# A change to a kernel

A Trainium2 kernel in raw Bass. Each change is traced through the code before it is run; then its result is given, and at the end why.

## The inputs

From the reference program:

~~~python
D_MODEL = 1024
BATCH = 1
SEQ = 256
DEPTH = 2
DEC_BATCH = 8
DEC_SEQ = 8
PAST_LEN = 1024
PAGE_SIZE = 128
N_EVEN = (DEPTH + 1) // 2
N_ODD = DEPTH // 2
D_A = D_MODEL // 2
DH_A = 64
H_A = D_A // DH_A
R_DECAY = 64
R_ICLR = 64
R_GATE = 128
A_PROJ = 3 * D_A + R_DECAY + R_ICLR + R_GATE
GN_EPS = 64e-5
D_B = D_MODEL // 2
H_B = 4
C_B = D_B // H_B
CHUNK = 128
D_C = D_MODEL // 2
H_C = 8
DH_C = D_C // H_C
CONV_W = 4
LRU_C = 8.0
D_D = D_MODEL // 2
H_D = 8
DH_D = D_D // H_D
DILATED = ((128, 1), (512, 4), (2048, 16))
WINDOW_MAX = 2048
ATT_BLOCK = 128
N_BUCKETS = 32
BUCKET_MAX_DIST = WINDOW_MAX
NEG_BIG = -1e30
N_GROUPS = 4
EXP_PER_GROUP = 4
N_EXPERTS = N_GROUPS * EXP_PER_GROUP
TOP_K_INNER = 2
D_EXPERT = 512
NORM_EPS = 1e-6
kernel_name = 'hybrid_rwkv7_gmlp_rglru_dilated_hmoe_step'
~~~

The reference program's inputs, by name, type and shape:

~~~text
x_prompt: float32 [1, 256, 1024]
x_sample: float32 [8, 8, 1024]
state_wkv: float32 [1, 8, 8, 64, 64]
state_shift: float32 [1, 8, 1792]
state_conv: float32 [1, 8, 3, 512]
state_rglru: float32 [1, 8, 512]
cache_k: float32 [1, 8, 1024, 8, 64]
cache_v: float32 [1, 8, 1024, 8, 64]
norm_mix: float32 [2, 1024]
norm_ffn: float32 [2, 1024]
norm_final: float32 [1024]
w_in_even: float32 [1, 1024, 2816]
w_out_even: float32 [1, 1024, 1024]
shift_mu: float32 [1, 1792]
decay_w0: float32 [1, 512]
decay_up: float32 [1, 64, 512]
iclr_a0: float32 [1, 512]
iclr_up: float32 [1, 64, 512]
gate_up: float32 [1, 128, 512]
key_k: float32 [1, 512]
key_a: float32 [1, 512]
bonus_r_k: float32 [1, 8, 64]
lnx_g: float32 [1, 512]
lnx_b: float32 [1, 512]
sgu_norm_g: float32 [1, 512]
sgu_norm_b: float32 [1, 512]
sgu_w: float32 [1, 4, 128, 128]
sgu_b: float32 [1, 4, 128]
w_in_odd: float32 [1, 1024, 2560]
w_out_odd: float32 [1, 1024, 1024]
conv_w: float32 [1, 4, 512]
conv_b: float32 [1, 512]
rgate_w: float32 [1, 8, 64, 64]
rgate_b: float32 [1, 512]
igate_w: float32 [1, 8, 64, 64]
igate_b: float32 [1, 512]
lru_lambda: float32 [1, 512]
rel_bias: float32 [32, 8]
router_group_w: float32 [2, 1024, 4]
router_group_b: float32 [2, 4]
router_expert_w: float32 [2, 1024, 16]
router_expert_b: float32 [2, 16]
exp_w_gate: float32 [2, 16, 1024, 512]
exp_w_up: float32 [2, 16, 1024, 512]
exp_w_down: float32 [2, 16, 512, 1024]
~~~

## The kernel

This version passes the check below. Parts that the changes do not touch are left out, as marked.

~~~python
from collections import namedtuple
from contextlib import ExitStack
import concourse.bass as bass
from concourse import mybir
F32 = mybir.dt.float32
F32R = mybir.dt.float32r
ALU = mybir.AluOpType
ACT = mybir.ActivationFunctionType
AX = mybir.AxisListType.X
P = 128
D = 1024
KT = D // P
# ... lines 13 to 18 left out
NE = 16
# ... lines 20 to 28 left out
MOE_CHUNKS = NE * EXPERT_CHUNKS
# ... lines 30 to 34 left out
AT_IN1 = AT_MOE0 + MOE_CHUNKS
AT_OUT1 = AT_IN1 + IN1_CHUNKS
AT_MOE1 = AT_OUT1 + OUT_CHUNKS
STREAM = AT_MOE1 + MOE_CHUNKS
# ... lines 39 to 50 left out
    at, out = 0, {}
# ... lines 52 to 83 left out
    return max(at for at in PHASES if at <= c)
# ... lines 85 to 101 left out
def decoder_layers(nc, ins, outs, stop=None):
    with ExitStack() as ctx:
# ... lines 104 to 106 left out
        def S(name):
            if name not in made:
                made[name] = ctx.enter_context(nc.semaphore(name))
            return made[name]
# ... lines 111 to 119 left out
        small = sb("small", [P, 380])
# ... lines 121 to 139 left out
        y_parts = overlay("y_parts", 20096, [P, 2, D], F32R)
# ... lines 141 to 163 left out
        lt = small[:, 0:60].rearrange("p (a b) -> p a b", a=3)
        ra = small[:, 60:120].rearrange("p (a b) -> p a b", a=3)
        rb = small[:, 120:180].rearrange("p (a b) -> p a b", a=3)
        rc = small[:, 180:240].rearrange("p (a b) -> p a b", a=3)
        rs = small[:, 288:324].rearrange("p (a b) -> p a b", a=12)
        eps_norm = small[:, 324:325]
        eps_gn = small[:, 325:326]
# ... lines 171 to 185 left out
        def heads_of(at, n=64, low=False):
            v = w_space[:, at:at + 8 * n] if low else arena[:, at:at + 8 * n]
            return v.rearrange("p (s t) -> p s t", s=8)
        def work_set(at, low=False):
# ... lines 190 to 204 left out
        w_end = small[:, 330:378].rearrange("p (a b) -> p a b", a=HT)
# ... lines 206 to 208 left out
        roots, rinv = small[:, 60:87], small[:, 87:114]
        gn_root, gn_rinv = small[:, 114:138], small[:, 138:162]
        mu_left, key_left, zero = small[:, 162:176], small[:, 176:180], small[:, 326:327]
        gates_rstd = state_flat[:, 192:243].rearrange("p (a b) -> p a b", a=3)
        gates_tok, rstd_tok = gates_rstd[:, :, 0:16], gates_rstd[:, :, 16:17]
        sums_sq = state_flat[:, 243:249].rearrange("p (h a) -> p h a", h=2)
        rms_base, rms_root = state_flat[:, 249:252], state_flat[:, 252:255]
# ... lines 216 to 250 left out
        def tile_product(eng, bank, slot, m, x_hi, x_lo, follow=False):
# ... lines 252 to 261 left out
        def norm_act(eng, i, split, ready=None, between=None):
# ... lines 263 to 271 left out
        def norm_root(eng, i):
            eng.wait_ge(S("norm_ms"), i + 1)
            eng.activation(s_root, ps[:, 2 if i == 2 else 0, 0:T], ACT.Sqrt, bias=eps_norm, scale=1.0 / D).then_inc(S("norm_root"), 1)
# ... lines 275 to 305 left out
        def dense_products(eng, at):
# ... lines 307 to 326 left out
            def down(c, e, it=None):
                eng.wait_ge(S("hid_lo_made"), e + 1 + (0 if it is None else it))
                for half in range(2):
                    chunk_ready(c + half, it)
                    for m in range(HT):
                        if half and (e + 1) % NE:
                            eng.wait_ge(S("down_added"), 2 * HT * e + m + 1 + (0 if it is None else 2 * HT * it))
                        elif half:
                            eng.wait_ge(S("final_added"), KT * (e // NE) + m + 1)
                        mm = half_product(eng, 4 + m, W_RING + (c - at + half) % 2, m, hid_hi, hid_lo, 0, True, True)
                        mm.then_inc(S("tile_done"), 1)
            return gate, up, down
# ... lines 339 to 379 left out
        def moe_pe(eng, layer, at, rest=lambda begun: None):
# ... lines 381 to 406 left out
        def dense_pe(eng, layer, at):
            ni, e0 = 1 + 2 * layer, NE * layer
            gate, up, down = dense_products(eng, at)
# ... lines 410 to 426 left out
            with eng.Fori(0, NE - 1) as it:
                gate(at + 4, e0 + 1, it)
                down(at + 6, e0, it)
                up(at + 8, e0 + 1, it)
            down(at + MOE_CHUNKS - 2, e0 + NE - 1)
            if layer:
                eng.wait_ge(S("final_added"), 2 * KT)
                for n in range(2):
                    for i in range(3):
                        turn_rows(eng, i, n, True).then_inc(S("rows_done"), 1)
            for name, n in (("turned_route", 4), ("gathered", 8), ("hid_turned", NE), ("moved", 32)):
                eng.sem_inc(S(name), n)
        def moe_act(eng, layer, at):
            first, second = HALF_BANKS[layer]
            if layer:
                tensor_did(eng, "s_out3")
                eng.activation(small[:, 327:328], eps_norm, ACT.Sqrt)
# ... lines 444 to 448 left out
            def squared(n):
                a, b = TOKEN_TILES[n % 3]
                eng.wait_ge(S("x_turned"), 6 * layer + n + 1)
                eng.activation(tok_lo[n // 3][0:b - a, n % 3, :], ps[0:b - a, first[n % 3], :], ACT.Square, accum_out=sums_sq[0:b - a, n // 3, n % 3:n % 3 + 1])\
                   .then_inc(S("squared"), 1)
# ... lines 454 to 457 left out
            for n in range(3):
                squared(n)
# ... lines 460 to 468 left out
            for n in range(3, 6):
                squared(n)
            eng.wait_ge(S("rms_base"), layer + 1)
            for i, (a, b) in enumerate(TOKEN_TILES):
                eng.wait_ge(S("squared"), 6 * layer + 4 + i)
                eng.activation(rms_root[0:b - a, i:i + 1], sums_sq[0:b - a, 1, i:i + 1], ACT.Sqrt, bias=rms_base[0:b - a, i:i + 1], scale=1.0 / D)\
# ... lines 475 to 487 left out
        def dense_split_hi(eng, at, c, it=None):
# ... lines 489 to 492 left out
        def dense_split_lo(eng, at, c, it=None):
# ... lines 494 to 533 left out
        def front_dve(eng, layer, at, i):
# ... lines 535 to 540 left out
            elif i == HT + 1:
                for n in range(3):
                    token_low(eng, layer, n)
                eng.wait_ge(S("squared"), 6 * layer + 3)
                eng.tensor_scalar(rms_base, sums_sq[:, 0, :], 1.0 / D, 1e-6, ALU.mult, ALU.add).then_inc(S("rms_base"), 1)
# ... lines 546 to 553 left out
        def moe_dve(eng, layer, at):
# ... lines 555 to 562 left out
            next_reads(eng, eng.reciprocal(rstd_tok, rms_root.unsqueeze(2)))
            raw_tok, bias = ps[:, second[0], 0:60].rearrange("p (a b) -> p a b", a=3), ps[:, second[0], 64:84]
            eng.tensor_tensor(lt[:, 0:2, :], raw_tok[:, 0:2, :], rstd_tok[:, 0:2, :].broadcast_to((P, 2, 20)), ALU.mult)
            next_reads(eng, eng.tensor_tensor(lt[0:64, 2, :], raw_tok[0:64, 2, :], rstd_tok[0:64, 2, :].broadcast_to((64, 20)), ALU.mult))
# ... lines 567 to 633 left out
        def dense_dve(eng, layer, at):
# ... lines 635 to 652 left out
            def add_down(e, it=None, c=None):
                done = "down_added" if it is not None else "final_added"
                for m in range(2 * HT):
                    more = 0 if it is None else 2 * HT * it
                    eng.wait_ge(S("tile_done"), tile(at + MOE_CHUNKS - 2 if it is None else at + 6, m) + (0 if it is None else EXPERT_TILES * it))
# ... lines 658 to 690 left out
        flag = small[:, 378:379].bitcast(mybir.dt.int32)
        tok_hi = overlay("tok_hi", 0, [P, 3, D], F32R)
# ... lines 693 to 710 left out
        LAST_DOWN = AT_MOE0 + MOE_CHUNKS - 1
# ... lines 712 to 719 left out
        final_w, y_rows = overlay("final_w", 0, [P, D], F32)[:, :], overlay("y_rows", D, [P, 3, D], F32)[:, :, :]
        def turn_rows(eng, i, n, stop=False):
            a, b = TOKEN_TILES[i]
            for k in range(HT):
                mm = eng.matmul(ps[0:b - a, FINAL_BANK[i][n], P * k:P * k + P], xt[:, HT * n + k, a:b], ident, start=(k == 0),
                                stop=(stop and k == HT - 1), skip_group_check=True)
            return mm
        def expert_chunk(at, e):
            return at + (EXPERT_CHUNKS * e - 2 if e else 0)
        def sorted_pe(eng, layer, at):
# ... lines 730 to 752 left out
            def down(c, e, between=None, halves=(0, 1), at_k={}):
                hh, hl = hid_parts(layer, e)
                eng.wait_ge(S("hid_lo_made"), e0 + e + 1)
                for n in halves:
                    if e % 4 == 0 and 4 * layer + e // 4:
                        eng.wait_ge(S("y_kept"), 2 * (4 * layer + e // 4 - 1) + n + 1)
                    if c + n == LAST_DOWN:
                        eng.wait_ge(S("last_parts"), 2)
                    else:
                        eng.wait_ge(S("w_lo_made"), c + n + 1)
                    hi, lo = (v(W_SLOT[c + n]).rearrange("p (k n) -> p k n", k=4) for v in (hi_slot, lo_slot))
                    out = ps[:, DOWN_BANK + n, :]
                    for k in range(HT):
                        if (n, k) in at_k:
                            at_k[n, k]()
                        if c + n == LAST_DOWN and k == 2:
                            eng.wait_ge(S("w_lo_made"), AT_IN1 + 1)
                        eng.matmul(out, hh[:, k, :], hi[:, k, :], start=(e % 4 == 0 and k == 0), stop=False)
                        eng.matmul(out, hh[:, k, :], lo[:, k, :], start=False, stop=False)
                        mm = eng.matmul(out, hl[:, k, :], hi[:, k, :], start=False, stop=(e % 4 == 3 and k == HT - 1))
                    mm.then_inc(S("tile_done"), 4)
                    if n == 0 and between is not None:
                        between()
            def gather():
                def part(k, i):
                    a, b = TOKEN_TILES[i]
                    cols = slice(P * k, P * k + P)
                    eng.matmul(ps[:, k, :], tok_hi[0:b - a, i, cols], select_r[0:b - a, i, :], start=(i == 0), stop=False)
                    mm = eng.matmul(ps[:, k, :], tok_lo[k // HT][0:b - a, i, P * (k % HT):P * (k % HT) + P], select_r[0:b - a, i, :], start=False, stop=(i == 2))
                    if i == 2:
                        mm.then_inc(S("gathered"), 1)
                eng.wait_ge(S("tok_low"), 6 * layer + 6)
                for i in range(3):
                    eng.wait_ge(S("select_made"), 3 * layer + i + 1)
                    for k in range(HT):
                        part(k, i)
                for k in range(HT, KT):
                    for i in range(3):
                        part(k, i)
            def scatter(q, ks):
                for k in ks:
                    eng.wait_ge(S("y_kept"), 2 * (4 * layer + q) + k // 4 + 1)
                    if k >= 3 and q == 3:
                        eng.wait_ge(S("final_added"), KT * layer + k - 2)
                    elif k >= 3:
                        eng.wait_ge(S("down_added"), 2 * HT * e0 + 32 * q + 4 * (k - 2))
                    out = ps[:, MOVE_BANK + k % 3, 0:T]
                    eng.matmul(out, y_hi[:, P * k:P * k + P], slot_rows[q], start=True, stop=False)
                    eng.matmul(out, y_lo[:, P * k:P * k + P], slot_rows[q], start=False, stop=True).then_inc(S("moved"), 1)
            def place_rows(g):
                bank = ROUTE_BANK[g]
                eng.wait_ge(S("x_lo_made"), KT * layer + bank + 1)
                eng.wait_ge(S("gates_tok"), layer + 1)
                for i, (a, b) in enumerate(TOKEN_TILES):
                    eng.transpose(ps[:, bank, a:b], select[0:b - a, i, g, :], ident[0:b - a, 0:b - a])
                for i, (a, b) in enumerate(TOKEN_TILES):
                    mm = eng.matmul(ps[:, bank, T:PG], select[0:b - a, i, g, :], gates_rstd[0:b - a, i, :], start=(i == 0), stop=(i == 2))
                mm.then_inc(S("turned_route"), 1)
            gather()
            place_rows(0)
            for e in range(NE):
                q, i = e // 4, e % 4
                c = expert_chunk(at, e)
                if e0 + e:
                    eng.wait_ge(S("silu_made"), HT * (e0 + e))
                product(c, q, GATE_BANK, (lambda: turn(e - 1)) if e else None)
                late = layer == 0 and e == NE - 1
                if e:
                    down(c + 2, e - 1, halves=(0,) if late else (0, 1))
                if e0 + e:
                    eng.wait_ge(S("hid_made"), e0 + e)
                if e == 0:
                    eng.wait_ge(S("route_kept"), 4 * layer + 1)
                product(c + (4 if e else 2), q, UP_BANK, (lambda: place_rows(e + 1)) if e < 3 else None)
                if q and i < 3:
                    scatter(q - 1, SCATTERED[i + 1])
            if layer == 0:
                down(at + MOE_CHUNKS - 6, NE - 2, halves=(1,), at_k={(1, 2): lambda: turn(NE - 1)})
                def scatter_first():
                    eng.wait_ge(S("down_added"), 2 * HT * e0 + 96)
                    scatter(3, range(3))
                down(at + MOE_CHUNKS - 2, NE - 1, at_k={(1, 3): scatter_first})
                scatter(3, range(3, 6))
                eng.wait_ge(S("w_lo_made"), AT_IN1 + 1)
                for k in range(KT):
                    first_tiles(eng, k)
                    if k < 2:
                        scatter(3, (6 + k,))
            else:
                eng.wait_ge(S("down_added"), 2 * HT * e0 + 96)
                for i, n in ((0, 0), (0, 1), (1, 0)):
                    turn_rows(eng, i, n)
# ... lines 845 to 858 stand in the diff
            e0 = NE * layer
            def hid_split(e):
                eng.wait_ge(S("hid_turned"), e0 + e + 1)
                eng.activation(hid_parts(layer, e)[0], ps[:, TURN_BANK, :].rearrange("p (k n) -> p k n", k=HT), ACT.Copy).then_inc(S("hid_hi_made"), 1)
            def y_keep(q, half):
                c = expert_chunk(at, 4 * q + 4) + 2 if q < 3 else at + MOE_CHUNKS - 2
                eng.wait_ge(S("tile_done"), tiles_through(c + half))
                if q and half == 0:
                    eng.wait_ge(S("moved"), 32 * layer + 8 * q)
                eng.activation(y_hi[:, 512 * half:512 * half + 512], ps[:, DOWN_BANK + half, :], ACT.Copy).then_inc(S("y_hi_kept"), 1)
            def gathered_hi(k):
                eng.wait_ge(S("gathered"), KT * layer + k + 1)
                eng.activation(x_hi[k], ps[:, k, :], ACT.Identity, bias=zero, scale=par(f"norm_ffn{layer}", k)).then_inc(S("x_hi_made"), 1)
            def route_kept(g):
                eng.wait_ge(S("turned_route"), 4 * layer + g + 1)
                eng.activation(slot_rows[g], ps[:, ROUTE_BANK[g], 0:T], ACT.Copy)
                eng.activation(slot_gates[:, g, :], ps[:, ROUTE_BANK[g], T:PG], ACT.Copy).then_inc(S("route_kept"), 1)
            split_hi(eng, at + 2)
            group_exp(eng, layer)
            for k in range(4):
                gathered_hi(k)
            pair_exp(eng, layer)
            for k in range(4, KT):
                gathered_hi(k)
            route_kept(0)
            split_hi(eng, at + 3)
            for e in range(NE):
                q, i = e // 4, e % 4
                c = expert_chunk(at, e)
                if e:
                    hid_split(e - 1)
                last = at + MOE_CHUNKS
                todo = [n for n in range(c + 4, c + (10 if e else 8)) if n < last]
                if layer == 0 and e == NE - 1:
                    todo[3] = AT_IN1
                for n in todo[0:1]:
                    split_hi(eng, n)
                eng.wait_ge(S("tile_done"), tiles_through(c + 1))
                if i == 0:
                    eng.wait_ge(S("route_kept"), 4 * layer + q + 1)
                eng.activation(h_tok_hid, ps[:, GATE_BANK, :], ACT.Silu, scale=slot_gates[:, q, NE:NE + 1]).then_inc(S("silu_made"), HT)
                for n in todo[1:3]:
                    split_hi(eng, n)
                if q and i == 0:
                    y_keep(q - 1, 0)
                    y_keep(q - 1, 1)
                for n in todo[3:4]:
                    split_hi(eng, n)
                for n in todo[4:]:
                    split_hi(eng, n)
                if e < 3:
# ... lines 910 to 916 stand in the diff
                hi, raw_ = hi_slot(W_SLOT[LAST_DOWN]), raw_chunk(LAST_DOWN)
                eng.wait_ge(S(f"raw_loaded{RAW_SLOT[LAST_DOWN]}"), 16 * RAW_LOADS[LAST_DOWN])
                eng.wait_ge(S("tile_done"), tiles_through(LAST_DOWN - 2))
                eng.activation(last_half(hi, 0), last_half(raw_, 0), ACT.Copy).then_inc(S("last_parts"), 1)
                eng.activation(last_half(hi, 1), last_half(raw_, 1), ACT.Copy).then_inc(S("w_hi_made"), 1)
                y_keep(3, 0)
                mix1_raw_hi(eng, 0)
                y_keep(3, 1)
                for k in range(1, KT):
                    mix1_raw_hi(eng, k)
            for name, n in (("norm_sq", 4), ("norm_root", 1), ("norm_hi", 2), ("gates_ch", 1), ("gate_rows", NE)):
                eng.sem_inc(S(name), n)
        def sorted_dve(eng, layer, at):
            e0 = NE * layer
            def hid_split(e):
                eng.wait_ge(S("hid_hi_made"), e0 + e + 1)
                hi, lo = hid_parts(layer, e)
                eng.tensor_tensor(lo, ps[:, TURN_BANK, :].rearrange("p (k n) -> p k n", k=HT), hi, ALU.subtract).then_inc(S("hid_lo_made"), 1)
            def add(q, ks):
                for k in ks:
                    eng.wait_ge(S("moved"), 32 * layer + 8 * q + k + 1)
                    mm = eng.tensor_tensor(xt[:, k, :], xt[:, k, :], ps[:, MOVE_BANK + k % 3, 0:T], ALU.add)
                    if q < 3:
                        mm.then_inc(S("down_added"), 4)
                    else:
                        mm.then_inc(S("final_added"), 1)
            def y_keep_lo(q, half):
                eng.wait_ge(S("y_hi_kept"), 2 * (4 * layer + q) + half + 1)
                cols = slice(512 * half, 512 * half + 512)
                eng.tensor_tensor(y_lo[:, cols], ps[:, DOWN_BANK + half, :], y_hi[:, cols], ALU.subtract).then_inc(S("y_kept"), 1)
            def gathered_lo(k):
                eng.wait_ge(S("x_hi_made"), KT * layer + k + 1)
                eng.scalar_tensor_tensor(x_lo[k], ps[:, k, :], par(f"norm_ffn{layer}", k), x_hi[k], ALU.mult, ALU.subtract).then_inc(S("x_lo_made"), 1)
            eng.sem_inc(S("gated"), NE)
            expert_choice(eng, layer)
            for k in range(4):
                gathered_lo(k)
            expert_gates(eng, layer)
            eng.tensor_tensor(gates_tok, gates_tok, rstd_tok.broadcast_to((P, 3, 16)), ALU.mult).then_inc(S("gates_tok"), 1)
            for k in range(4, KT):
                gathered_lo(k)
            split_lo(eng, at + 2)
            split_lo(eng, at + 3)
            for e in range(NE):
                q, i = e // 4, e % 4
                c = expert_chunk(at, e)
                if e:
                    hid_split(e - 1)
                if q:
                    add(q - 1, SCATTERED[i])
                last = at + MOE_CHUNKS
                todo = [n for n in range(c + 4, c + (10 if e else 8)) if n < last]
                if layer == 0 and e == NE - 1:
                    todo[3:4] = []
                ahead = 5 if e else 2
                for n in todo[0:ahead][0:3]:
                    split_lo(eng, n)
                if q and i == 0:
                    y_keep_lo(q - 1, 0)
                    y_keep_lo(q - 1, 1)
                for n in todo[3:ahead]:
                    split_lo(eng, n)
                if e == NE - 1 and layer == 0:
                    eng.wait_ge(S("w_hi_made"), AT_IN1)
                    eng.tensor_tensor(lo_slot(W_SLOT[AT_IN1]), raw_chunk(AT_IN1), hi_slot(W_SLOT[AT_IN1]), ALU.subtract).then_inc(S("w_lo_made"), 1)
                if i == 0:
                    eng.wait_ge(S("route_kept"), 4 * layer + q + 1)
                eng.wait_ge(S("silu_made"), HT * (e0 + e + 1))
                eng.wait_ge(S("tile_done"), tiles_through(c + (3 if e == 0 else 4 if layer == 0 and e == NE - 1 else 5)))
                eng.scalar_tensor_tensor(h_tok_hid, h_tok_hid, slot_gates[:, q, e:e + 1], ps[:, UP_BANK, :], ALU.mult, ALU.mult).then_inc(S("hid_made"), 1)
                for n in todo[ahead:]:
                    split_lo(eng, n)
            hid_split(NE - 1)
            if layer == 0:
                hi, lo, raw_ = hi_slot(W_SLOT[LAST_DOWN]), lo_slot(W_SLOT[LAST_DOWN]), raw_chunk(LAST_DOWN)
                eng.wait_ge(S("last_parts"), 1)
                eng.tensor_tensor(last_half(lo, 0), last_half(raw_, 0), last_half(hi, 0), ALU.subtract).then_inc(S("last_parts"), 1)
                eng.wait_ge(S("w_hi_made"), AT_IN1 + 1)
                eng.tensor_tensor(last_half(lo, 1), last_half(raw_, 1), last_half(hi, 1), ALU.subtract).then_inc(S("w_lo_made"), 1)
                y_keep_lo(3, 0)
                add(3, range(3))
                mix1_raw_lo(eng, 0)
                y_keep_lo(3, 1)
                for k in range(3, KT):
                    add(3, (k,))
                    mix1_raw_lo(eng, k - 2)
                for k in range(KT - 2, KT):
                    mix1_raw_lo(eng, k)
            else:
                y_keep_lo(3, 0)
                y_keep_lo(3, 1)
                eng.sem_inc(S("final_added"), KT)
            eng.sem_inc(S("down_added"), 32)
            for name, n in (("norm_rstd", 1), ("norm_h", KT), ("norm_lo", 2)):
                eng.sem_inc(S(name), n)
        sq_left = [overlay(f"sq_left{n}", 6144 - LOW + 512 * n, [P, 512], F32)[:, :] for n in range(6)]
        def final_rows(n):
            a, b = TOKEN_TILES[n % 3]
            return b - a, ps[0:b - a, FINAL_BANK[n % 3][n // 3], :], y_rows[0:b - a, n % 3, 512 * (n // 3):512 * (n // 3) + 512]
        def final_act(eng):
            def root(i):
                m = final_rows(i)[0]
                eng.wait_ge(S("rms_base"), 3)
# ... lines 1020 to 1051 stand in the diff
                if i % 2 == 0:
                    eng.wait_ge(S("w_lo_made"), c + 1)
                if i >= 8:
                    eng.wait_ge(S(f"{n}_taken"), i - 7)
                mm = tile_product(eng, i % 8, W_SLOT[c], i % 2, h_hi, h_lo)
                mm.then_inc(S("tile_done"), 1)
        def out_proj_act(eng, at, done=0):
            for c in range(done, OUT_CHUNKS):
                split_hi(eng, at + c)
        def out_proj_dve(eng, n, at, done=0):
            for c in range(done, 2):
                split_lo(eng, at + c)
            for i in range(KT):
                eng.wait_ge(S("tile_done"), tile(at, i))
                eng.tensor_tensor(xt[:, i, :], xt[:, i, :], ps[:, i, 0:T], ALU.add).then_inc(S(f"{n}_taken"), 1)
                if i in (1, 3):
                    split_lo(eng, at + 2 + i // 2)
                front_dve(eng, 1, AT_MOE1, i)
        R_T, K_T, V_T = xs[:, 0:4, :], xs[:, 4:8, :], xs[:, 8:12, :]
        flat = lambda v: v.rearrange("p a b -> p (a b)")
        def prompt_sample(v, lead=0):
            return v[:, 0:TP], v[:, TP:T].rearrange("p (b s) -> p b s", b=NB)
        IN0_BANK = [n % 4 for n in range(2 * IN0_CHUNKS)]
        MIXED = [sum(i < A_TILES for i in IN0_ORDER[:n + 1]) for n in range(2 * IN0_CHUNKS)]
        K_MIXED, R_MIXED, V_MIXED = 6, 10, 14
        SPANS = ((0, 0), (P, 0), (T - P, 64))
        def mix0_act(eng):
            eng.wait_ge(S("constants_set"), 2)
            for q in range(4):
                eng.wait_ge(S(f"x_loaded{q // 2}"), 16)
                eng.activation(squares(0)[:, 2 * q:2 * q + 2, :], xt[:, 2 * q:2 * q + 2, :], ACT.Square).then_inc(S("norm_sq"), 1)
            split_hi(eng, AT_IN0)
            norm_root(eng, 0)
            split_hi(eng, AT_IN0 + 1)
            norm_split_hi(eng, 0)
            eng.wait_ge(S("small_loaded"), 16 * 7)
            eng.wait_ge(S("mix0_vector"), MIX0_VECTOR["left_made"])
            def lora_in():
                eng.wait_ge(S("shift_mixed"), 1)
                eng.activation(xs[0:64, 12, :], xs[0:64, 12, :], ACT.Tanh).then_inc(S("lora_in"), 1)
            def gate_in():
                eng.wait_ge(S("shift_mixed"), 2)
                eng.activation(xs[:, 13, :], xs[:, 13, :], ACT.Sigmoid).then_inc(S("lora_in"), 1)
            def sgu_squares():
                eng.wait_ge(S("mix0_vector"), MIX0_VECTOR["sgu_centred"])
                eng.activation(sq_gv, gv, ACT.Square).then_inc(S("sgu_sq"), 1)
            def decay():
                for j in range(HT):
                    eng.wait_ge(S("lora_done"), j + 1)
                    eng.activation(s1[:, j, :], ps[:, 4 + j, 0:T], ACT.Sigmoid, bias=par("decay_w0", j)).then_inc(S("decay_sig"), 1)
            def iclr():
                for j in range(HT):
                    eng.wait_ge(S("lora_done"), HT + j + 1)
                    eng.activation(s4[:, j, :], ps[:, 4 + j, 0:T], ACT.Sigmoid, bias=par("iclr_a0", j)).then_inc(S("iclr_made"), 1)
            def key_squares():
                for j in range(HT):
                    eng.wait_ge(S("shift_mixed"), K_MIXED - HT + j + 1)
                    eng.activation(s6[:, j, :], K_T[:, j, :], ACT.Square, scale=par("key_k", j)).then_inc(S("kk_sq"), 1)
            def key_factor():
                eng.wait_ge(S("iclr_made"), HT)
                for j in range(HT):
                    eng.activation(s5[:, j, :], s4[:, j, :], ACT.Identity, bias=key_left[:, j:j + 1], scale=par("key_a", j)).then_inc(S("key_factor"), 1)
            def roots_made():
                eng.wait_ge(S("mix0_vector"), MIX0_VECTOR["roots_in"])
                eng.activation(roots, roots, ACT.Sqrt).then_inc(S("roots_made"), 1)
            def decays(i):
                eng.wait_ge(S("mix0_vector"), MIX0_VECTOR["log_prev"])
                to, src, scale = ((s3, s2, -0.6065306597126334), (s1, s1, -0.6065306597126334), (s2, s2, 0.6065306597126334))[i]
                eng.activation(to, src, ACT.Exp, scale=scale).then_inc(S("decays_made"), 1)
            def vn_shifted():
                eng.wait_ge(S("mix0_vector"), MIX0_VECTOR["vn_scaled"])
                for j in range(HT):
                    eng.activation(gv[:, j, :], gv[:, j, :], ACT.Identity, bias=par("sgu_b", j)).then_inc(S("vn_made"), 1)
            def vn_rows():
                for i in range(3):
                    eng.wait_ge(S("vn_turned"), i + 1)
                    n = P if i < 2 else TS
                    eng.activation(vn_tok[0:n, i, :], ps[0:n, 5 + i, :], ACT.Copy).then_inc(S("vn_tok_made"), 1)
            def bonus_kept():
                eng.wait_ge(S("mix0_vector"), MIX0_VECTOR["reads_made"])
# ... lines 1132 to 1173 left out
            eng.activation(gn_root, ps[:, 0, 0:24], ACT.Sqrt, bias=eps_gn, scale=1.0 / 64).then_inc(S("gn_root"), 1)
# ... lines 1175 to 1177 left out
        def mix0_dve(eng):
            eng.memset(small[:, 0:60], 0.0).then_inc(S("constants_set"), 1)
            eng.memset(zero, 0.0)
            eng.memset(eps_norm, 1e-6)
# ... lines 1182 to 1493 left out
        def wkv_pe(eng):
# ... lines 1495 to 1516 left out
            def turn_rows(bank, high, low):
                for j in range(HT):
                    eng.transpose(ps[:, bank, P * j:P * j + P], high[:, j, T - P:T], ident)
                for j in range(HT):
                    mm = eng.transpose(ps[0:TS, bank, P * j:P * j + P], low[:, j, TP:T], ident)
                mm.then_inc(S("wkv_product2"), 1)
# ... lines 1523 to 1672 left out
            turn_rows(7, V_T, V_T)
# ... lines 1674 to 1693 left out
            turn_rows(5, K_T, s4)
# ... lines 1695 to 1993 left out
        def mix1_act(eng):
            eng.activation(small[:, 327:328], eps_norm, ACT.Sqrt)
# ... lines 1996 to 2093 left out
            eng.activation(lru_m, lru_m, ACT.Sqrt, scale=0.25).then_inc(S("mix1_scalar"), 1)
# ... lines 2095 to 2543 left out
                out1_rows(eng, i, (0, 1, 2, 3), False, True).then_inc(S("tile_done"), 1)
            for i in range(HT, KT):
                out1_rows(eng, i, range(KT), True, True).then_inc(S("tile_done"), 1)
                front_pe(eng, 1, i)
        def out1_rows(eng, i, ks, start, stop):
            c = AT_OUT1 + i // 2
            if i == 2 and not stop:
                vector_did(eng, "out_lo")
            else:
                eng.wait_ge(S("w_lo_made"), c + 1)
            hi, lo = (v(W_SLOT[c]).rearrange("p (m k n) -> p m k n", m=2, k=KT) for v in (hi_slot, lo_slot))
            out = ps[:, i, 0:T]
            for k in ks:
                y_hi_, y_lo_ = (attn_hi[:, k - HT, :], attn_lo[:, k - HT, :]) if k >= HT else (h_hi[:, k, :], h_lo[:, k, :])
                eng.matmul(out, hi[:, i % 2, k, :], y_hi_, start=(start and k == ks[0]), stop=False)
                eng.matmul(out, hi[:, i % 2, k, :], y_lo_, start=False, stop=False)
                mm = eng.matmul(out, lo[:, i % 2, k, :], y_hi_, start=False, stop=(stop and k == ks[-1]))
            return mm
        def mix1_pool(eng):
            eng.wait_ge(S("bias_loaded"), 64)
            eng.wait_ge(S("norm_lo"), 6)
            for h in range(8):
                eng.tensor_tensor(bias_p[:, h, :], bias_p[:, h, :], count_p, ALU.add)
            eng.tensor_tensor(bias_s, bias_s, count_s, ALU.add).then_inc(S("biases_made"), 1)
        @block.sync
        def _(eng):
            for q in range(2):
                eng.dma_start(xt[:, 4 * q:4 * q + 4, :], ins["x"][:, 4 * q:4 * q + 4, :]).then_inc(S(f"x_loaded{q}"), 16)
            eng.dma_start(consts[:, 0:2 * P], ins["consts"][:, 0:2 * P]).then_inc(S("norm_loaded"), 16)
            eng.dma_start(params[:, :], ins["params"]).then_inc(S("norm_loaded"), 16)
            for c in range(2):
                load_chunk(eng, c)
            for to, name in ((router[:, :, :, :], "router"), (shift0, "shift0"), (lora, "lora"), (sw, "sgu_w"), (sw8, "sgu_w8")):
                eng.dma_start(to, ins[name]).then_inc(S("small_loaded"), 16)
            eng.dma_start(consts[:, 2 * P:NCONST], ins["consts"][:, 2 * P:NCONST]).then_inc(S("small_loaded"), 16)
            eng.dma_start(sbias, ins["sgu_bias"].broadcast_to((P, HT, T))).then_inc(S("small_loaded"), 16)
            for c in range(2, RAW_RING):
                load_chunk(eng, c)
            eng.dma_start(swkv, ins["wkv0"]).then_inc(S("wkv0_loaded"), 16)
            for c in range(RAW_RING, AT_MOE0 + RAW_RING):
                load_chunk(eng, c)
            eng.wait_ge(S("out0_taken"), 1)
            eng.wait_ge(S("states_stored"), 32)
            for c in range(AT_MOE0 + RAW_RING, AT_IN1 + RAW_RING):
                load_chunk(eng, c)
            eng.wait_ge(S("tile_done"), tiles_through(AT_IN1 - 1))
            eng.wait_ge(S("w_lo_made"), AT_IN1 + 1)
            for to, name in ((lru_w, "lru_gates"), (conv0, "conv0"), (lru0, "lru0")):
                eng.dma_start(to, ins[name]).then_inc(S("lru_loaded"), 16)
            for to, name in ((bias_p, "bias_prompt"), (bias_s, "bias_sample")):
                eng.dma_start(to, ins[name]).then_inc(S("bias_loaded"), 16)
            for n in KV_LOADS[0:4]:
                load_kv(eng, n)
            for to, name in ((count_p, "count_prompt"), (count_s, "count_sample")):
                eng.dma_start(to, ins[name]).then_inc(S("bias_loaded"), 16)
            load_chunk(eng, AT_IN1 + RAW_RING)
            for n in KV_LOADS[4:6]:
                load_kv(eng, n)
            for c in range(AT_IN1 + RAW_RING + 1, AT_IN1 + 9):
                load_chunk(eng, c)
            for n in KV_LOADS[6:10]:
                load_kv(eng, n)
            load_chunk(eng, AT_IN1 + 9)
            for n in KV_LOADS[10:14]:
                load_kv(eng, n)
            load_chunk(eng, AT_OUT1 + 2)
            for n in KV_LOADS[14:18]:
                load_kv(eng, n)
            load_chunk(eng, AT_OUT1)
            for n in KV_LOADS[18:26]:
                load_kv(eng, n)
            load_chunk(eng, AT_OUT1 + 1)
            for n in KV_LOADS[26:]:
                load_kv(eng, n)
            for c in range(AT_OUT1 + RAW_RING, AT_MOE1 + RAW_RING):
                load_chunk(eng, c)
            eng.wait_ge(S("out1_taken"), 1)
            for c in range(AT_MOE1 + RAW_RING, STREAM):
                load_chunk(eng, c)
            for name, n in (("gathered", 2 * KT), ("route_kept", 8), ("gated", 2 * NE)):
                eng.wait_ge(S(name), n)
            eng.dma_start(final_w, ins["final_w"].broadcast_to((P, D))).then_inc(S("final_w_loaded"), 16)
            for i, (a, b) in enumerate(TOKEN_TILES):
                eng.wait_ge(S("y_scaled"), i + 1)
                eng.wait_ge(S("y_second"), i + 1)
                eng.dma_start(outs["y"][0:b - a, i, :], y_rows[0:b - a, i, :]).then_inc(S("y_stored"), 16)
            eng.wait_ge(S("y_stored"), 48)
        @block.scalar
        def _(eng):
            mix0_act(eng)
            out_proj_act(eng, AT_OUT0, 2)
            moe_act(eng, 0, AT_MOE0)
            mix1_act(eng)
            out_proj_act(eng, AT_OUT1, 2)
            moe_act(eng, 1, AT_MOE1)
            final_act(eng)
        @block.vector
        def _(eng):
            mix0_dve(eng)
            moe_dve(eng, 0, AT_MOE0)
            mix1_dve(eng)
            out_proj_dve(eng, "out1", AT_OUT1, 2)
            moe_dve(eng, 1, AT_MOE1)
            final_dve(eng)
        @block.tensor
        def _(eng):
            mix0_pe(eng)
            def second_layer(begun):
                mix1_pe(eng, begun)
                moe_pe(eng, 1, AT_MOE1)
            moe_pe(eng, 0, AT_MOE0, second_layer)
        @block.gpsimd
        def _(eng):
            eng.memset(hid_hi[:, 0, :].bitcast(F32), 1.0).then_inc(S("warm_set"), 1)
            eng.wait_ge(S("norm_loaded"), 32)
            eng.wait_ge(S("small_loaded"), 16 * 7)
            rows, at = router[:, :, :, :].rearrange("p l k n -> p (l k) n"), PCOL["norm_ffn0"][0]
            eng.tensor_tensor(rows, rows, params[:, at:at + 2 * KT].unsqueeze(2).broadcast_to((P, 2 * KT, 20)), ALU.mult).then_inc(S("router_scaled"), 1)
            eng.wait_ge(S("vn_made"), HT)
            eng.dma_start(outs["chunk_v"], gv[:, :, TP:T]).then_inc(S("chunk_v_stored"), 16)
            eng.wait_ge(S("in0_taken"), IN0_ORDER.index(A_TILES - 3) + 1)
            eng.dma_start(outs["shift"], shift_out).then_inc(S("shift_stored"), 16)
            eng.wait_ge(S("state_made"), 5)
            eng.dma_start(outs["wkv_p"], state[:, :, :]).then_inc(S("states_stored"), 16)
            eng.wait_ge(S("sample_state"), HT)
            eng.wait_ge(S("states_stored"), 16)
            eng.dma_start(outs["wkv_s"], swkv).then_inc(S("states_stored"), 16)
            mix1_pool(eng)
            eng.wait_ge(S("in1_taken"), V_DONE)
            eng.dma_start(outs["value"], v1).then_inc(S("value_stored"), 16)
            eng.dma_start(outs["key"], k1).then_inc(S("rows_stored"), 16)
            eng.wait_ge(S("mix1_vector"), MIX1_VECTOR["xc_made"])
            eng.dma_start(outs["conv"], conv_out).then_inc(S("rows_stored"), 16)
            eng.wait_ge(S("mix1_vector"), MIX1_VECTOR["lru_kept"])
            eng.dma_start(outs["lru"], lru_out).then_inc(S("rows_stored"), 16)
            eng.wait_ge(S("rows_stored"), 48)
            for name, n in (("value_stored", 16), ("chunk_v_stored", 16), ("shift_stored", 16), ("states_stored", 32)):
                eng.wait_ge(S(name), n)
def lay_consts():
    import numpy as np
    c = np.zeros((P, NCONST), np.float32)
    def put(name, a):
        at, n = CCOL[name]
        c[:a.shape[0], at:at + n] = a
    i, j = np.arange(64)[:, None], np.arange(64)[None, :]
    twice = lambda a: np.concatenate([a, a], 0).astype(np.float32)
    block = lambda n: (i // n) == (j // n)
    put("ident", np.eye(P))
    put("ones", np.ones((P, P)))
    put("head_ones", np.kron(np.eye(2), np.ones((64, 64))))
    t = np.arange(T)
    starts = np.where(t < TP, t % C == 0, (t - TP) % NS == 0)
    put("reset", np.broadcast_to(1.0 - starts, (P, T)))
    put("mask_prompt", twice(np.concatenate([i < j, i <= j], 1)))
    put("mask_sample", twice(np.concatenate([(i < j) & block(8), (i <= j) & block(8)], 1)))
    put("diag8", twice((i < j) & block(8)))
    put("low8", twice((i > j) & block(8)))
    put("low16", twice((i > j) & block(16) & ~block(8)))
    put("low32", twice((i > j) & block(32) & ~block(16)))
    put("low64", twice((i > j) & ~block(32)))
    put("eye64", twice(i == j))
    put("own_batch", twice(np.arange(TS)[:, None] // NS == np.arange(NB)[None]))
    ii, jj = np.arange(P)[:, None], np.arange(P)[None]
    put("tri", (ii <= jj).astype(np.float32))
    put("first", np.broadcast_to(np.concatenate([4.0 - np.arange(4), 16.0 - np.arange(16)]), (P, 20)))
    r = np.arange(P)
    same = ((r // 64)[:, None] == np.arange(16)[None] // 8) & ((r % 8)[:, None] == np.arange(16)[None] % 8)
    put("same_query", np.concatenate([same & ((r // 32) % 2 == jp)[:, None] for jp in range(2)], 1))
# ... lines 2712 to 2723 left out
def lay_out(inputs):
# ... lines 2725 to 2729 left out
    x = np.concatenate([g["x_prompt"].reshape(TP, D), g["x_sample"].reshape(TS, D)], 0)
# ... lines 2731 to 2736 left out
    place(AT_IN0, g["w_in_even"][0].reshape(D, 2 * IN0_CHUNKS, P)[:, list(IN0_ORDER)].reshape(D, -1), 2)
    place(AT_OUT0, g["w_out_even"][0], 2)
    place(AT_IN1, g["w_in_odd"][0].reshape(D, 2 * IN1_CHUNKS, P)[:, list(IN1_ORDER)].reshape(D, -1), 2)
    place(AT_OUT1, g["w_out_odd"][0], 2)
    for layer, at in enumerate((AT_MOE0, AT_MOE1)):
        for e in range(NE):
# ... lines 2743 to 2746 left out
            d = at + MOE_CHUNKS - 2 if e == NE - 1 else at + EXPERT_CHUNKS * (e + 1)
# ... lines 2748 to 2753 left out
        at, n = PCOL[name]
# ... lines 2755 to 2768 left out
    a["final_w"] = g["norm_final"].reshape(1, D)
# ... lines 2770 to 2804 left out
OUTS = {"y": (P, 3, D), "shift": (P, A_TILES, 9), "wkv_p": (P, HT, 64), "wkv_s": (P, HT, NB, 64), "chunk_v": (P, HT, TS),
        "conv": (P, HT, 27), "lru": (P, HT, 9), "key": (P, HT, T), "value": (P, HT, T)}
def gather(o):
    rows = lambda v: v.transpose(2, 1, 0).reshape(v.shape[2], -1)
    y = o["y"].transpose(1, 0, 2).reshape(3 * P, D)[:T]
# ... lines 2810 to 2814 left out
    return (y[None, :TP], y[TP:].reshape(NB, NS, D), wkv_p, shift[None, :1], conv[None, None, :3], lru[None, :1],
# ... lines 2816 to 2829 left out
~~~

## The check

Each version is built for the chip and then run in the instruction-level simulator with its race detector on. The run must end, and the outputs must be finite and agree with the reference within bounds. A version can fail by a data race, a semaphore race, a deadlock, NaN or inf, wrong values, a read of memory that it has not written, or a refusal by the build. The simulator fills memory that was never written with NaN and refuses most reads of bytes that still belong to an earlier tile.

## Change 1, to the kernel above

~~~diff
--- before.py
+++ after.py
@@ -845,14 +845,15 @@
                 turn(NE - 1)
                 for i, n in ((1, 1), (2, 0)):
                     turn_rows(eng, i, n)
-                down(at + MOE_CHUNKS - 2, NE - 1, lambda: turn_rows(eng, 2, 1))
-                for n in range(2):
+                def last_rows(n):
                     eng.wait_ge(S("y_kept"), 2 * (4 * layer + 3) + n + 1)
                     cols = slice(512 * n, 512 * n + 512)
                     for i, (a, b) in enumerate(TOKEN_TILES):
                         out = ps[0:b - a, FINAL_BANK[i][n], :]
                         eng.matmul(out, slot_rows[3][:, a:b], y_hi[:, cols], start=False, stop=False, skip_group_check=True)
                         eng.matmul(out, slot_rows[3][:, a:b], y_lo[:, cols], start=False, stop=True, skip_group_check=True).then_inc(S("rows_done"), 1)
+                down(at + MOE_CHUNKS - 2, NE - 1, lambda: turn_rows(eng, 2, 1), at_k={(1, 3): lambda: last_rows(0)})
+                last_rows(1)
             for name, n in (("norm_ms", 1), ("gates_back", 1), ("gate_bc", NE)):
                 eng.sem_inc(S(name), n)
         def sorted_act(eng, layer, at):
@@ -910,7 +911,6 @@
                     route_kept(e + 1)
             hid_split(NE - 1)
             if layer:
-                eng.activation(small[:, 327:328], eps_norm, ACT.Sqrt)
                 y_keep(3, 0)
                 y_keep(3, 1)
             else:
@@ -1020,32 +1020,43 @@
                 eng.wait_ge(S("squared"), 16 + i)
                 eng.activation(rms_root[0:m, i:i + 1], sums_sq[0:m, 1, i:i + 1], ACT.Sqrt, bias=rms_base[0:m, i:i + 1], scale=1.0 / D)\
                    .then_inc(S("rms_root"), 1)
+            eng.activation(small[:, 327:328], eps_norm, ACT.Sqrt)
             for n in range(6):
                 m, row, _ = final_rows(n)
                 eng.wait_ge(S("rows_done"), n + 1)
                 eng.activation(sq_left[n][0:m, :], row, ACT.Square, accum_out=sums_sq[0:m, n // 3, n % 3:n % 3 + 1]).then_inc(S("squared"), 1)
-            for i in range(3):
-                root(i)
-            for i in range(3):
+                if n > 2:
+                    root(n - 3)
+            for i in range(2):
                 m, _, out = final_rows(3 + i)
                 eng.wait_ge(S("final_weighted"), 4 + i)
                 eng.wait_ge(S("final_rstd"), i + 1)
                 eng.activation(out, out, ACT.Identity, bias=zero[0:m, :], scale=rstd_tok[0:m, i, :]).then_inc(S("y_second"), 1)
         def final_dve(eng):
             eng.wait_ge(S("final_w_loaded"), 16)
-            for n in range(6):
+            def weighted(n):
                 m, row, out = final_rows(n)
                 eng.wait_ge(S("squared"), 13 + n)
                 eng.tensor_tensor(out, row, final_w[0:m, 512 * (n // 3):512 * (n // 3) + 512], ALU.mult).then_inc(S("final_weighted"), 1)
-                if n == 2:
-                    eng.tensor_scalar(rms_base, sums_sq[:, 0, :], 1.0 / D, 1e-6, ALU.mult, ALU.add).then_inc(S("rms_base"), 1)
-            for i in range(3):
+            def scaled_first(i):
                 m, _, out = final_rows(i)
                 eng.wait_ge(S("rms_root"), 7 + i)
                 eng.reciprocal(rstd_tok[0:m, i, :], rms_root[0:m, i:i + 1]).then_inc(S("final_rstd"), 1)
                 eng.wait_ge(S("final_rstd"), i + 1)
                 eng.wait_ge(S("final_weighted"), i + 1)
                 eng.tensor_scalar(out, out, rstd_tok[0:m, i, :], None, ALU.mult).then_inc(S("y_scaled"), 1)
+            for n in range(3):
+                weighted(n)
+            eng.wait_ge(S("squared"), 15)
+            eng.tensor_scalar(rms_base, sums_sq[:, 0, :], 1.0 / D, 1e-6, ALU.mult, ALU.add).then_inc(S("rms_base"), 1)
+            weighted(3)
+            scaled_first(0)
+            weighted(4)
+            scaled_first(1)
+            scaled_first(2)
+            m, row, out = final_rows(5)
+            eng.wait_ge(S("squared"), 18)
+            eng.scalar_tensor_tensor(out, row, rstd_tok[0:m, 2, :], final_w[0:m, 512:1024], ALU.mult, ALU.mult).then_inc(S("y_second"), 1)
         def project_pe(eng, n, at, chunks):
             for i in range(2 * chunks):
                 c = at + i // 2
~~~

### Trace

1. The hunks in order.
- PE, layer 1 tail: the loop over `n` becomes `last_rows(n)`. `last_rows(0)` is called inside the last `down` at `(1, 3)`, `last_rows(1)` after it. Touches `FINAL_BANK`, `DOWN_BANK`, `y_hi`, `y_lo`, `slot_rows[3]`, `y_kept`, `rows_done`.
- ACT, `sorted_act`: the dummy `Sqrt` into `small[:, 327:328]` is removed before `y_keep(3, 0)`.
- ACT, `final_act`: the dummy `Sqrt` is inserted before the squares; `root(n - 3)` follows squares 3, 4, 5; the scaling loop shrinks to `range(2)`.
- DVE, `final_dve`: reordered into `weighted` and `scaled_first`; piece 5 becomes one `scalar_tensor_tensor` that increments `y_second`.

2. PE wait inside `down`. At n=1, k=3 `last_rows(0)` waits `y_kept` at 2*(4+3)+0+1 = 15. Can this block on itself? The increment is DVE's `y_keep_lo(3, 0)`, which waits `y_hi_kept` 15 from ACT's `y_keep(3, 0)`. That one waits `tile_done` at `tiles_through(c)` for half 0, and half 0 has already issued `mm.then_inc(S("tile_done"), 4)`. Its other wait, `moved` 32+24 = 56, is met by `scatter(2, ...)` at e = 12 to 14. Neither ACT nor DVE needs half 1 before these, so the wait is met.

3. Banks under the inserted matmuls. At that point `DOWN_BANK + 1` holds an open sum with k=3 still to come, while `last_rows(0)` writes `FINAL_BANK[i][0]` with `start=False`. The constants for `FINAL_BANK` are left out. The old order already wrote `turn_rows(eng, 2, 1)` between the halves, and the other five row groups before `down`, each opening with `start=(k == 0)`. Any of them placed in `DOWN_BANK` or `DOWN_BANK + 1` would have cleared bits of a sum that e=12 to 14 left open. The Trainium skill's PSUM page says clearing is per bank and quadrant, so an add without `first_mm` elsewhere leaves the open sum's bits alone. The inserted matmuls have no start flag at all. `turn_rows(eng, 2, 1)` is the `between` call at n=0, so all three `[i][0]` groups and `[2][1]` exist before their additions. ACT reads bank `DOWN_BANK` for `y_keep(3, 0)` while PE writes `DOWN_BANK + 1`: different banks.

4. `rows_done` order. `last_rows(0)` gives 1, 2, 3 for i=0, 1, 2; `last_rows(1)` gives 4, 5, 6. ACT waits `rows_done` n+1 and reads `FINAL_BANK[n % 3][n // 3]`, so n=0 is [0][0], n=3 is [0][1], n=5 is [2][1]. One engine increments it, and matmuls complete in program order. The counts match.

5. The moved dummy `Sqrt`. It reads `eps_norm` (column 324) and writes column 327; no printed line reads column 327. `zero` is column 326, untouched. No semaphore hangs on it.

6. ACT final loop. Layers 0 and 1 leave `squared` at 12. Squares n=0, 1, 2 bring 13, 14, 15. n=3 brings 16, then `root(0)` waits `rms_base` 3 and `squared` 16. Does DVE reach the third `rms_base` without a later square? DVE does `weighted(0)` to `weighted(2)` with waits 13, 14, 15, then waits 15 again, then increments `rms_base`. It does, so `root(0)` proceeds. n=4 gives 17 and `root(1)` waits 17; n=5 gives 18 and `root(2)` waits 18. No cycle.

7. Concurrent use of `sums_sq`. DVE reads `sums_sq[:, 0, :]`, columns 243 to 245 of `state_flat`, while ACT square 3 may write `sums_sq[:, 1, 0]`, column 246. The bytes are disjoint. DVE's row 0 reads follow `squared` 15.

8. DVE sequence: `weighted(3)` waits 16, `scaled_first(0)` waits `rms_root` 7, `weighted(4)` waits 17, `scaled_first(1)` waits 8, `scaled_first(2)` waits 9. Each root comes right after its square on ACT, so each wait ends. `weighted(n)` reads a bank only after its square has completed, so ACT and DVE do not meet in one bank.

9. The new `scalar_tensor_tensor`. Inputs: `row` in PSUM, `final_w` in SBUF, pointer scalar `rstd_tok[0:m, 2, :]` in SBUF; one PSUM tensor input, all from partition 0, m = 64. The scalar was written by `reciprocal(...).then_inc(S("final_rstd"), 1)` for i=2, and `scaled_first(2)` waited `final_rstd` 3. `squared` 18 puts it behind square 5. Its arithmetic, row * rstd * final_w, equals the former two steps. Operands are legal and the value is right.

10. ACT scaling loop. i=0 waits `final_weighted` 4, made by `weighted(3)`; i=1 waits 5, made by `weighted(4)`. No one needs 6 any more. `final_rstd` 1 and 2 come from DVE in order. These waits hold.

11. Who increments `y_second`? Now three increments: ACT for tile 0, ACT for tile 1, and DVE for tile 2. The consumer is sync: `eng.wait_ge(S("y_second"), i + 1)` followed by the DMA out of `y_rows[0:b - a, i, :]`. Formerly ACT made all three in tile order, so value 1 meant tile 0. Does anything order DVE's increment behind ACT's? DVE's last instruction has behind it `rms_root` 9, `final_rstd` 3 and `squared` 18. ACT satisfies all of those with `root(2)`, which it issues before the first Identity of the scaling loop. No DVE wait names `y_second` or anything made by the Identity activations. So DVE's increment and ACT's two are unordered.

12. Trace of the waits. After `root(2)`, ACT runs Identity(0), Identity(1); DVE runs reciprocal, `tensor_scalar` for tile 2, then the fused product. At sync i=0, `y_second` 1 may be ACT's tile 0 or DVE's tile 2. At i=1, value 2 may be ACT 0 plus DVE, with `y_rows[:, 1, 512:1024]` still being written by ACT. Does `y_scaled` help? It is DVE's count for first halves only; `y_scaled` 2 says nothing of ACT. Only value 3 at i=2 needs all three. So waits 1 and 2 can be met by different increments, and in the bad orders the DMA reads a second half that ACT has not finished.

13. Weighing. The PE insertion, the reordered roots and the fused operand close. The fault is the shared `y_second`: two engines count into one semaphore with intermediate thresholds. The ambiguity exists whatever the timing; the resulting read of `y_rows` during ACT's write is possible only on some orders. Forecast: the race detector reports a semaphore race on `y_second`, with the data race on `y_rows` as its consequence.

Verdict before the run: it fails with a semaphore race (chance of passing: 6 in 100).

### Result

The version failed with a semaphore race.

~~~text
SemaphoreRace: DVE (I-4589) increments semaphore 130:y_second from 2 to 3 and is not ordered after SP (I-612)'s wait for it >= 1, which can be met by Activation (I-2328) (incremented it to 1) and also by this update: on hardware the wait may pass after either.
~~~

## Trying a fix

Steps 11 and 12 found this. The message's DVE increment of `y_second` is the fused product for tile 2; the Activation one is an Identity, and SP's wait >= 1 belongs to tile 0. A repair needs one counting engine per semaphore: `final_weighted` is DVE's alone, and its sixth count is free.

~~~diff
--- before.py
+++ after.py
@@ -1057,5 +1057,5 @@
             m, row, out = final_rows(5)
             eng.wait_ge(S("squared"), 18)
-            eng.scalar_tensor_tensor(out, row, rstd_tok[0:m, 2, :], final_w[0:m, 512:1024], ALU.mult, ALU.mult).then_inc(S("y_second"), 1)
+            eng.scalar_tensor_tensor(out, row, rstd_tok[0:m, 2, :], final_w[0:m, 512:1024], ALU.mult, ALU.mult).then_inc(S("final_weighted"), 1)
         def project_pe(eng, n, at, chunks):
             for i in range(2 * chunks):
@@ -2637,5 +2637,8 @@
             for i, (a, b) in enumerate(TOKEN_TILES):
                 eng.wait_ge(S("y_scaled"), i + 1)
-                eng.wait_ge(S("y_second"), i + 1)
+                if i < 2:
+                    eng.wait_ge(S("y_second"), i + 1)
+                else:
+                    eng.wait_ge(S("final_weighted"), 6)
                 eng.dma_start(outs["y"][0:b - a, i, :], y_rows[0:b - a, i, :]).then_inc(S("y_stored"), 16)
             eng.wait_ge(S("y_stored"), 48)
~~~

`y_second` now counts only ACT's tiles 0 and 1, in order. DVE's five `weighted` calls and the fused product bring `final_weighted` to 6, so SP's last wait covers tile 2's second half, and `y_scaled` 3 its first. ACT's waits for 4 and 5 stay safe, since the sixth count follows the counted ones on DVE. No wait forms a cycle. The remaining risk is a fault elsewhere, such as in the unprinted bank map, that this race hid. Chance of passing: 91 in 100.

The patched version passed the check.

The run confirms that `y_second` counted by ACT alone, with tile 2 released by `final_weighted` 6, passes; the patched version was not run on a chip. The patch cures the fault and adds no order between ACT and DVE, so the fused product and the reordered roots stay. A DVE wait for `y_second` 2 before the fused product would also mend it, but would hold DVE behind both Identities. So the sentence above that a repair needs one counting engine per semaphore is too strict: two engines may count into one semaphore where their increments are ordered as the waits on it need. The bank map was not tested alone.

## Why change 1 failed

The deciding rule comes from the message: a wait must not be one that different, unordered increments can meet. An increment that a `>=` wait did not count is safe if it is ordered after the wait or after the increments that the wait counted.

Before the change ACT made all three `y_second` increments in tile order, so each value named one tile.

The engines share no order except semaphores, so on a chip an early DVE increment could release the DMA of tile 0 or 1 before ACT has finished that half. That order is not run, and the printed run did not take it.

The trace in hindsight. The forecast was right. Step 11 decided it by asking who increments `y_second`, and step 12 named the intermediate thresholds.

Step 11 has one false clause: "ACT satisfies all of those with `root(2)`". `final_rstd` 3 comes from DVE's own `reciprocal`; ACT supplies `rms_root` 9 by `root(2)` and `squared` 18 by the square before it. The missing order is unaffected.

Steps 3 and 8 rest on left-out bank numbers (`FINAL_BANK`, `DOWN_BANK`). The patched version keeps the moved matmuls, the reordered roots and the fused operand, so those doubts are settled for the simulator only.

The `y_rows` data race in steps 12 and 13 is a consequence of the shared count that the message does not report. In the patched version, tiles 0 and 1 wait on ACT's own count.

To carry over. When one piece of work moves to another engine but keeps its `then_inc`, list every engine that increments that semaphore and every threshold below the total. Check that each increment that a wait does not count is ordered after that wait, or after the increments that it counts.
